# A change to a kernel

A Trainium2 kernel in Tile. Each change is traced through the code before it is run; then its result is given, and at the end why.

## The inputs

From the reference program:

~~~python
D_MODEL = 1024
BATCH = 1
SEQ = 256
DEPTH = 2
N_A_LAYERS = DEPTH // 2
N_B_LAYERS = DEPTH - N_A_LAYERS
N_DENSE_FFN = (DEPTH + 1) // 2
N_MOE_FFN = DEPTH // 2
RMS_EPS = 1e-6
ROPE_THETA = 500000.0
NEG_INF = -1e30
MLA_HEADS = 16
MLA_NOPE_DIM = 64
MLA_ROPE_DIM = 32
MLA_V_DIM = 64
MLA_Q_LORA = 384
MLA_KV_LORA = 256
MLA_QK_DIM = MLA_NOPE_DIM + MLA_ROPE_DIM
MLA_DOWN_DIM = MLA_Q_LORA + MLA_KV_LORA + MLA_ROPE_DIM
Q_BLOCK = 128
DSW_BRANCHES = ((128, 1), (512, 4), (2048, 16))
N_BR = len(DSW_BRANCHES)
DSW_HEADS = 16
DSW_HEAD_DIM = 64
DSW_ROT_DIM = DSW_HEAD_DIM // 4
DSW_WIDTH = DSW_HEADS * DSW_HEAD_DIM
DSW_BLOCK = 128
FFN_DIM = 2816
N_EXPERTS = 8
TOP_K = 2
EXPERT_DIM = 3584
kernel_name = "yoco_mla_dilated_moe_trunk"
_drawn_inputs = setup_inputs
def setup_inputs(seed: int = 0) -> dict:
    key = jax.random.key(seed)
    ks = iter(jax.random.split(key, 32))
    def w(shape, fan_in):
        return jax.random.normal(next(ks), shape, jnp.float32) * (fan_in ** -0.5)
    def gain(shape):
        return 1.0 + 0.05 * jax.random.normal(next(ks), shape, jnp.float32)
    x = jax.random.normal(next(ks), (BATCH, SEQ, D_MODEL), jnp.float32)
    offs = jax.random.randint(next(ks), (BATCH, 1), 0, 8192, dtype=jnp.int32)
    positions = offs + jnp.arange(SEQ, dtype=jnp.int32)[None, :]
    return {
        "x": x,
        "positions": positions,
        "norm_attn": gain((DEPTH, D_MODEL)),
        "norm_ffn": gain((DEPTH, D_MODEL)),
        "mla_w_down": w((N_A_LAYERS, D_MODEL, MLA_DOWN_DIM), D_MODEL),
        "mla_q_norm": gain((N_A_LAYERS, MLA_Q_LORA)),
        "mla_w_uq": w((N_A_LAYERS, MLA_Q_LORA, MLA_HEADS * MLA_QK_DIM), MLA_Q_LORA),
        "mla_kv_norm": gain((N_A_LAYERS, MLA_KV_LORA)),
        "mla_w_ukv": w((N_A_LAYERS, MLA_KV_LORA, MLA_HEADS * (MLA_NOPE_DIM + MLA_V_DIM)), MLA_KV_LORA),
        "mla_w_o": w((N_A_LAYERS, MLA_HEADS * MLA_V_DIM, D_MODEL), MLA_HEADS * MLA_V_DIM),
        "dsw_kv_norm": gain((D_MODEL,)),
        "dsw_w_kv": w((D_MODEL, 2 * N_BR * DSW_WIDTH), D_MODEL),
        "dsw_w_q": w((N_B_LAYERS, D_MODEL, N_BR * DSW_WIDTH), D_MODEL),
        "dsw_w_o": w((N_B_LAYERS, DSW_WIDTH, D_MODEL), DSW_WIDTH),
        "ffn_w_gate": w((N_DENSE_FFN, D_MODEL, FFN_DIM), D_MODEL),
        "ffn_w_up": w((N_DENSE_FFN, D_MODEL, FFN_DIM), D_MODEL),
        "ffn_w_down": w((N_DENSE_FFN, FFN_DIM, D_MODEL), FFN_DIM),
        "moe_router": w((N_MOE_FFN, D_MODEL, N_EXPERTS), D_MODEL),
        "moe_w_gate": w((N_MOE_FFN, N_EXPERTS, D_MODEL, EXPERT_DIM), D_MODEL),
        "moe_w_up": w((N_MOE_FFN, N_EXPERTS, D_MODEL, EXPERT_DIM), D_MODEL),
        "moe_w_down": w((N_MOE_FFN, N_EXPERTS, EXPERT_DIM, D_MODEL), EXPERT_DIM),
        "final_norm": gain((D_MODEL,)),
    }
def setup_inputs(seed=0):
    import zlib
    import numpy as np
    out = dict(_drawn_inputs(seed))
    spreads = {}
    factors = {}
    for name, (base, spread) in spreads.items():
        noise = np.random.default_rng([zlib.crc32(name.encode()), seed]).standard_normal(out[name].shape)
        drawn = base * np.exp(spread * noise) if base else spread * noise
        out[name] = __import__('jax').numpy.asarray(drawn.astype(out[name].dtype))
    for name, factor in factors.items():
        out[name] = (out[name] * factor).astype(out[name].dtype)
    return out
~~~

## The kernel

This version passes the check below. Parts that the changes do not touch are left out, as marked.

~~~python
import math
from collections import deque
from contextlib import ExitStack
import numpy as np
import concourse.bass as bass
import concourse.bacc as bacc
import concourse.tile as tile
from concourse import mybir
F32 = mybir.dt.float32
F32R = mybir.dt.float32r
BF16 = mybir.dt.bfloat16
I32 = mybir.dt.int32
AF = mybir.ActivationFunctionType
OP = mybir.AluOpType
AX = mybir.AxisListType
PSUM = bass.MemoryType.PSUM
P = 128
T = 256
NT = T // P
D = 1024
KD = D // P
# ... lines 22 to 32 left out
NE, ED = 8, 3584
EC = ED // 512
C_ID = 0
# ... lines 36 to 40 left out
HALVES = (slice(0, 512), slice(512, 1024))
def _constants():
# ... lines 43 to 48 left out
    for tt in range(NT):
# ... lines 50 to 59 left out
    e = np.arange(NE)
    c[:, C_TIE:C_TIE + 64] = np.where(e[None] < e[:, None], 0.0, np.finfo(np.float32).tiny).reshape(1, 64)
    for j, (half, groups) in enumerate(((ROPE // 2, (0, ROPE // 2)), (ROT // 2, (0,)))):
        f = np.power(np.float32(THETA), -np.arange(half, dtype=np.float32) * np.float32(1.0 / half))
        for s in range(0, P, 64):
            for g in groups:
# ... lines 66 to 68 left out
RS, PS = 2048, 1024
# ... lines 70 to 72 left out
class Stream:
    def __init__(self, nc):
        self.nc = nc
        self.tiles, self.pieces = [], []
# ... lines 77 to 82 left out
    def add(self, src, ks, n):
        i = len(self.tiles)
        self.tiles.append((src, sum(ks) * n))
        at = 0
        for k in ks:
            self.pieces.append((i, at, k, n))
            at += k * n
        self.left[i] = len(ks)
    def add_whole(self, src):
        self.whole.append(len(self.tiles))
        self.tiles.append((src, RS))
# ... lines 94 to 96 left out
    def give_back(self, i):
        self.free.append(self.raw.pop(i)[1])
        self.load()
    def add_raw(self, pool, n, tag="raw"):
        self.free.extend([(pool, tag)] * n)
# ... lines 102 to 110 left out
    def split(self):
        if self.n_split >= len(self.pieces):
            return False
        i, at, k, n = self.pieces[self.n_split]
# ... lines 115 to 120 left out
        self.nc.scalar.copy(wh[:, :s], t[:, at:at + s])
        self.nc.vector.tensor_sub(wl[:, :s], t[:, at:at + s], wh[:, :s].bitcast(F32))
        self.ready.append((wh, wl))
        self.n_split += 1
        self.left[i] -= 1
        if not self.left[i]:
            del self.raw[i]
            self.free.append(pool)
            self.load()
        return True
    def take(self):
        self.n_taken += 1
        while self.n_split < self.n_taken + HL - 2 and self.split():
            pass
        _, _, k, n = self.pieces[self.n_taken - 1]
        wh, wl = self.ready.popleft()
        return wh[:, :k * n].rearrange("p (k n) -> p k n", k=k), wl[:, :k * n].rearrange("p (k n) -> p k n", k=k), k
def rest_of_experts(nc, tc, a, h, parts, over, psum, sb, late, xt, ident):
    V, A, PE = nc.vector, nc.scalar, nc.tensor
    x = sb.tile([P, NT, D], F32, name="x")
    V.tensor_add(x, *parts[:2])
    V.tensor_add(x, x, parts[2])
    xT = sb.tile([P, KD, T], F32, name="xT")
    for tt in range(NT):
        for j in range(2):
            b = psum.tile([P, 512], F32, name="b4", tag="b4")
            for k in range(4):
                PE.transpose(b[:, k * P:(k + 1) * P], x[:, tt, (4 * j + k) * P:(4 * j + k + 1) * P], ident)
            V.tensor_copy(xT[:, 4 * j:4 * j + 4, tt * P:(tt + 1) * P], b.rearrange("p (k t) -> p k t", k=4))
    for e in range(NE):
        with tc.For_i(0, EC) as c:
            w = {}
            for nm in ("moe_gate", "moe_up", "moe_down"):
                src = a[nm][e, bass.ds(c, 1)].rearrange("c t p n -> p (c t) n")
                at = {"moe_gate": [(late, "raw")] * 2, "moe_up": [(xt, "xah"), (xt, "xal")]}.get(nm, [(sb, "d0"), (sb, "d1")])
                w[nm] = [pl.tile([P, RS], F32, name="raw", tag=tag) for pl, tag in at]
                for t in range(2):
                    nc.sync.dma_start(w[nm][t], src[:, t])
            for tt in range(NT):
                ps = []
                for i, nm in enumerate(("moe_gate", "moe_up")):
                    b = psum.tile([P, 512], F32, name=f"b{i}", tag=f"b{i}")
                    for k in range(KD):
                        PE.matmul(b, xT[:, k, tt * P:(tt + 1) * P], w[nm][k // 4][:, k % 4 * 512:k % 4 * 512 + 512],
                                  start=k == 0, stop=k == KD - 1)
                    ps.append(b)
                sg = sb.tile([P, 512], F32, name="sg")
                A.activation(sg, ps[0], AF.Silu)
                V.tensor_mul(sg, ps[1], sg)
                b = psum.tile([P, 512], F32, name="b2", tag="b2")
                for k in range(4):
                    PE.transpose(b[:, k * P:(k + 1) * P], sg[:, k * P:(k + 1) * P], ident)
                hT = sb.tile([P, 512], F32, name="hT")
                A.copy(hT, b)
                for n in range(2):
                    b = psum.tile([P, 512], F32, name="b3", tag="b3")
                    for k in range(4):
                        PE.matmul(b, hT[:, k * P:(k + 1) * P], w["moe_down"][n][:, k * 512:(k + 1) * 512],
                                  start=k == 0, stop=k == 3)
                    y = h[:, tt, n * 512:(n + 1) * 512]
                    V.scalar_tensor_tensor(y, b, over[:, tt, e:e + 1], y, op0=OP.mult, op1=OP.add)
def build(nc, tc, ctx, a, out):
    def pool(stack, name, bufs=1, space=None):
        kw = {} if space is None else {"space": space}
        return stack.enter_context(tc.tile_pool(name=name, bufs=bufs, reuse_waits="tile", **kw))
    const = pool(ctx, "const")
    psum = pool(ctx, "psum", 1, PSUM)
    state = pool(ctx, "state")
    gains = pool(ctx, "gains")
    tiny = pool(ctx, "tiny", 3)
    V, A, G, PE = nc.vector, nc.scalar, nc.gpsimd, nc.tensor
    S = Stream(nc)
    def add_tiles(w, n):
        per, m = w.shape[2] // n, PS // n
        for t in range(w.shape[0]):
            S.add(w[t], [min(m, per - i) for i in range(0, per, m)], n)
    w = a["w_down_q"]
    for i in range(2):
        S.add(w[0, :, i * 2 * QL:(i + 1) * 2 * QL], [2], QL)
    add_tiles(w[1:], QL)
    add_tiles(a["w_down_kv"], 288)
    for g in range(4):
        add_tiles(a["w_uq"][g:g + 1], 384)
        add_tiles(a["w_ukv"][g:g + 1], 512)
    add_tiles(a["mla_wo"], D)
    t = 0
    for n in FCH:
        for w in ("ffn_gate", "ffn_up"):
            add_tiles(a[w][t:t + KD * n // RS], n)
        t += KD * n // RS
    add_tiles(a["ffn_down"], D)
    for g in range(8):
        for w in ("dsw_k", "dsw_q", "dsw_v"):
            add_tiles(a[w][g], 384)
    add_tiles(a["dsw_wo"], D)
    order = [(e, c) for e in range(NE) for c in range(EC)]
# ... lines 217 to 225 stand in the diff
    S.halves = pool(ctx, "halves", HL)
    late = pool(ctx, "raw_late", 2)
    xt_pool = pool(ctx, "xt", 1)
    mla = ExitStack()
    mw = pool(mla, "mla_work")
    h = state.tile([P, NT, D], F32, name="h")
    xs = a["x"].rearrange("(t p) d -> p t d", p=P)
    cst = const.tile([P, C_N], F32, name="cst")
    def gain(name, pl=None, tag=None):
        src = a["gain_" + name]
        t = gains.tile([P, D], F32, name="gain") if pl is None else pl.tile([P, src.shape[0]], F32, name=tag or "gain_" + name)
        n = src.shape[0]
        nc.sync.dma_start(t[:, :n], bass.AP(tensor=src.tensor, offset=src.offset, ap=[[0, P], [1, n]]))
        return t
    nc.sync.dma_start(h[:, 0], xs[:, 0])
    nc.sync.dma_start(cst[:, :P], a["cst"][:, :P])
    gT = mw.tile([P, KD], F32, name="gT")
    nc.sync.dma_start(gT, a["gains_T"][:, :KD])
    gT2 = const.tile([P, 2, KD], F32, name="gT2")
    S.add_raw(raw, 2)
    nc.sync.dma_start(h[:, 1], xs[:, 1])
    nc.sync.dma_start(cst[:, P:], a["cst"][:, P:])
    S.add_raw(raw, 1)
    def positions(j, work):
        t = work.tile([P, T], I32, name="pos")
        src = a["positions"]
        nc.sync.dma_start(t, bass.AP(tensor=src.tensor, offset=src.offset + j * T, ap=[[0, P], [1, T]]))
        return t
    pos = positions(0, mw)
    nc.sync.dma_start(gT2.rearrange("p g k -> p (g k)"), a["gains_T"][:, KD:])
    S.add_raw(raw, RAW - 3)
    rt = const.tile([P, KD, 2 * NE], F32R, name="rt")
    ident = cst[:, C_ID:C_ID + P]
    iota = cst[:, C_IOTA:C_IOTA + P]
    half = const.tile([P, 2], F32, name="half")
    V.memset(half, -0.5)
    def bank(i, w=512):
        return psum.tile([P, 512], F32, name=f"b{i}", tag=f"b{i}")
    def mm3(o, xh, xl, wh, wl, start, stop):
        PE.matmul(o, xl, wh, start=start, stop=False)
        PE.matmul(o, xh, wh, start=False, stop=False)
        PE.matmul(o, xh, wl, start=False, stop=stop)
    def split_to(hi, lo, src):
        return A.copy(hi, src), V.tensor_sub(lo, src, hi.bitcast(F32))
    def rms(src, n, junk, eps):
        ssq = tiny.tile([P, 1], F32, name="ssq")
        A.activation(junk, src, AF.Square, accum_out=ssq)
        ms = tiny.tile([P, 1], F32, name="ms")
        V.tensor_scalar(ms, ssq, 1.0 / n, eps, op0=OP.mult, op1=OP.add)
        r = tiny.tile([P, 1], F32, name="r")
        G.tensor_tensor(r, ms, half[:, :1], op=OP.pow)
        return r
    def scaled(o, src, r, g):
        V.scalar_tensor_tensor(o, src, r, g, op0=OP.mult, op1=OP.mult)
    def to_halves(x, hi, lo, tt, classes=1):
# ... lines 281 to 286 left out
        return split_to(hi, lo, x)
    def to_T(src, xh, xl, tt, banks):
        for j, b in enumerate(banks):
            for k in range(4):
                PE.transpose(b[:, k * P:(k + 1) * P], src[:, (4 * j + k) * P:(4 * j + k + 1) * P], ident)
            ks = slice(4 * j, 4 * j + 4)
            to_halves(b.rearrange("p (k t) -> p k t", k=4), xh[:, ks], xl[:, ks], tt)
    def mean(ssq):
        ms = tiny.tile([P, 1], F32, name="ms")
        V.scalar_tensor_tensor(ms, ssq[:, :1], EPS, ssq[:, 1:], op0=OP.add, op1=OP.add)
        return ms
    def root(ms):
        r = tiny.tile([P, 1], F32, name="r")
        G.tensor_tensor(r, ms, half[:, :1], op=OP.pow)
        return r
    def square_of_h(tt, n, junk, ssq):
        A.activation(junk, h[:, tt, HALVES[n]], AF.Square, scale=1.0 / 32, accum_out=ssq[:, n:n + 1])
    def mean_of_h(tt, junks):
        ssq = tiny.tile([P, 2], F32, name="ssq2")
        for n, junk in enumerate(junks):
            square_of_h(tt, n, junk, ssq)
        return mean(ssq)
    def rms_of_h(tt, junk):
        return root(mean_of_h(tt, [junk[:, cols] for cols in HALVES]))
    def norm_T(g, dst, banks):
        with tc.high_priority():
            xn = xt_pool.tile([P, NT, D], F32, name="xn", tag="o")
            for tt in range(NT):
                r = rms_of_h(tt, xn[:, tt])
                for cols in HALVES:
                    scaled(xn[:, tt, cols], h[:, tt, cols], r, g[:, cols])
                to_T(xn[:, tt], *dst, tt, [bank(b) for b in banks[tt]])
    def gained_T(gains, banks, classes=1):
        x = xt_pool.tile([P, NT, KD, P], F32, name="xn", tag="o")
        parts = []
        with tc.high_priority():
            for tt in range(NT):
                for j, b in enumerate(banks[tt]):
                    b = bank(b)
                    for k in range(4):
                        PE.transpose(b[:, k * P:(k + 1) * P], h[:, tt, (4 * j + k) * P:(4 * j + k + 1) * P], ident)
                    parts.append((tt, slice(4 * j, 4 * j + 4), b.rearrange("p (k t) -> p k t", k=4)))
        after = ()
        for g, dst in gains:
            with ExitStack() as order:
                if after:
                    for i in after:
                        order.enter_context(tc.issue_after(i.ins))
                else:
                    order.enter_context(tc.high_priority())
                for tt, ks, b in parts:
                    V.tensor_mul(x[:, tt, ks], b, g[:, ks, None].to_broadcast([P, 4, P]))
                    after = to_halves(x[:, tt, ks], *(d[:, ks] for d in dst), tt, classes)
    def xt(name):
        return tuple(xt_pool.tile([P, KD, T], F32R, name=f"{name}{s}", tag=f"xa{s}") for s in "hl")
# ... lines 342 to 345 left out
    def proj(outs, xh, xl, kk, n, step=None, of=natural):
        c = 0
        while c < kk:
            wh, wl, k = S.take()
            for tt in range(NT):
                for i in range(k):
                    mm3(outs[tt][:, :n], of(xh, c + i, tt), of(xl, c + i, tt), wh[:, i], wl[:, i], c + i == 0, c + i == kk - 1)
# ... lines 353 to 355 left out
    def proj_T(banks, xh, xl, kk, n, step=None, taken=()):
        c, m = 0, n // P
        taken = deque(taken)
        while c < kk:
            wh, wl, k = taken.popleft() if taken else S.take()
            for j in range(m):
                o = banks[j // 2][:, j % 2 * T:j % 2 * T + T]
                cols = slice(j * P, (j + 1) * P)
                for i in range(k):
                    first = c + i == 0 and j % 2 == 0
                    last = c + i == kk - 1 and j in (m - 1, j | 1)
                    PE.matmul(o, wh[:, i, cols], xl[:, c + i], start=first, stop=False)
                    PE.matmul(o, wh[:, i, cols], xh[:, c + i], start=False, stop=False)
                    PE.matmul(o, wl[:, i, cols], xh[:, c + i], start=False, stop=last)
# ... lines 370 to 372 left out
    def out_proj(oh, ol, kk, banks, tail, step):
        ws = []
        for c in range(kk):
            step(c)
            wh, wl, _ = S.take()
            ws.append((c, wh, wl))
            if c < kk - tail:
                out_mm(oh, ol, kk, banks, ws, range(NT))
                ws = []
        for tt in range(NT):
            for n in range(2):
                out_mm(oh, ol, kk, banks, ws, [tt], [n])
                with tc.high_priority():
                    V.tensor_add(h[:, tt, n * 512:(n + 1) * 512], banks[tt][n], h[:, tt, n * 512:(n + 1) * 512])
    def out_mm(oh, ol, kk, banks, ws, tts, ns=range(2)):
        for c, wh, wl in ws:
            for tt in tts:
                for n in ns:
                    mm3(banks[tt][n], oh[:, c, tt * P:(tt + 1) * P], ol[:, c, tt * P:(tt + 1) * P],
                        wh[:, 0, n * 512:(n + 1) * 512], wl[:, 0, n * 512:(n + 1) * 512], c == 0, c == kk - 1)
    bg = deque()
    def run(n=1):
        while bg and n > 0:
            bg.popleft()()
            n -= 1
    def swapped(o, src):
        for r in range(0, P, 32):
            A.copy(o[r:r + 32], src[r ^ 32:(r ^ 32) + 32])
    zero = mw.tile([P, 512], BF16, name="zero")
    V.memset(zero, 0.0)
    b = bank(7)
    for _ in range(WARM):
# ... lines 405 to 408 left out
    for tt in range(NT):
        ms = mean_of_h(tt, [bank(2), bank(3)])
        eps0.append(mw.tile([P, 1], F32, name=f"eps{tt}"))
        V.tensor_scalar(eps0[tt], ms, EPS, None, op0=OP.mult)
        r0.append(root(ms))
    g_lora = gain("lora", mw)
    causal = mw.tile([P, T], F32, name="causal")
    nc.sync.dma_start(causal, a["masks"][:, :T])
    def angles(j, pos, co, si, work):
# ... lines 418 to 421 left out
        V.tensor_scalar(ang, ang, cst[:, C_FREQ + j:C_FREQ + j + 1], None, op0=OP.mult)
        V.tensor_scalar(ki, ang, 1.0 / (2 * math.pi), None, op0=OP.mult)
        V.tensor_copy(kf, ki)
        for part in (6.28125, 1.93500518798828125e-3, 3.01991598195675e-07):
            V.scalar_tensor_tensor(ang, kf, -part, ang, op0=OP.mult, op1=OP.add)
        V.tensor_scalar(ang, ang, 3.1415925, -3.1415925, op0=OP.min, op1=OP.max)
        V.tensor_scalar(co, ang, -1.0, None, op0=OP.mult)
        V.tensor_max(co, co, ang)
        V.tensor_scalar(co, co, -1.0, math.pi / 2, op0=OP.mult, op1=OP.add)
        A.activation(si, ang, AF.Sin)
        A.activation(co, co, AF.Sin)
# ... lines 433 to 463 left out
    for tt in range(NT):
        later.append(lora(bkv[tt][:, :KVL], KVL, g_lora[:, QL:QL + KVL], ckvT, bank(4 + tt), tt))
        src = bkv[tt][:, KVL:KVL + ROPE].rearrange("p (s d) -> p s d", s=2)
        for at in (0, 64 + ROPE // 2):
# ... lines 468 to 476 left out
        for rows, dst in zip((slice(0, 64), slice(64, P)), dsts):
# ... lines 478 to 480 left out
        for tt in range(NT):
# ... lines 482 to 489 left out
    oTh, oTl = (mw.tile([P, KD, T], F32R, name=f"oT{s}") for s in "hl")
# ... lines 491 to 493 left out
        V.tensor_tensor_reduce(pt, src, mask, scale=-scale, scalar=1e30, op0=OP.add, op1=OP.min, accum_out=neg)
        A.activation(pt, pt, AF.Exp, bias=neg, scale=-1.0, accum_out=sm)
# ... lines 496 to 565 left out
        for tt in range(NT):
# ... lines 567 to 586 left out
    fT = tuple(fw.tile([P, FK, T], F32R, name=f"fT{s}") for s in "hl")
    turns = gains.tile([P, D], F32, name="gain")
# ... lines 589 to 591 left out
    for n in FCH:
        for i in range(2):
# ... lines 594 to 598 left out
            if not i:
                sg = []
                for j, t in enumerate(b):
                    sg.append(fw.tile([P, 512], F32, name=f"sg{j}"))
                    A.activation(sg[j], t, AF.Silu)
        hb = []
        for j, t in enumerate(b):
            hb.append(fw.tile([P, 512], F32, name=f"hb{j}", bufs=2))
# ... lines 607 to 619 left out
    xq = tuple(late.tile([P, RS], F32R, name="raw").rearrange("p (k t) -> p k t", k=KD) for _ in "hl")
    masks = dx.tile([P, NT * DK], F32, name="masks")
    nc.sync.dma_start(masks, a["masks"][:, T:])
    router = dx.tile([P, KD, NE], F32, name="router")
# ... lines 624 to 628 left out
    for tt in range(NT):
        rs.append(dx.tile([P, P], F32, name=f"rs{tt}"))
        r = root(mean_of_h(tt, [bank(6), bank(7)]))
        V.tensor_copy(rs[tt], r.to_broadcast([P, P]))
    def factors():
        b = bank(3)
        for tt in range(NT):
            PE.matmul(b[:, :T].rearrange("p (c i) -> p c i", c=4)[..., tt * 32:tt * 32 + 32], rs[tt],
                      ident.rearrange("p (i c) -> p c i", c=4), start=True, stop=True)
        row = dx.tile([P, T], F32, name="row")
# ... lines 639 to 641 left out
        for tt in range(NT):
            PE.transpose(b[:, T + tt * P:T + (tt + 1) * P], row[:, tt * P:(tt + 1) * P], ident)
        V.tensor_copy(rcol, b[:, T:].rearrange("p (t n) -> p t n", t=NT)[:, :, 0])
    bg.append(factors)
    bg.append(lambda: split_to(rt[:, :, :NE], rt[:, :, NE:], router))
    dw = pool(dsw, "dsw_attn")
    oT = xt_pool.tile([P, KD, T], F32, name="oT1", tag="o")
    dsw_scale = 1.0 / math.sqrt(HD)
    rot = [0, 3]
    def rb():
        rot[0] ^= 1
        return bank(3 + rot[0])
    def next4():
        rot[1] = (rot[1] + 1) % 4
        return bank((0, 1, 2, 5)[rot[1]])
    def turned(nm, b0, b1):
        t = dw.tile([P, NBR, T], F32, name=f"d{nm}T", bufs=2)
        u = dw.tile([P, NBR, T], F32, name="dsw", bufs=2)
        parts = ((slice(0, 2), b0.rearrange("p (j t) -> p j t", j=2)), (slice(2, 3), b1[:, None, :T]))
        for js, b in parts:
# ... lines 662 to 665 left out
        hi, lo = (dw.tile([P, T], F32R, name=f"d{nm}T{x}", bufs=2) for x in "hl")
        split_to(hi, lo, t[:, 0])
        return t, hi, lo
    def dsw_pair(g):
        c = {"pt": {}, "pT": {}}
        qT, kT, v = qTs[g], kTs[g], vs[g]
        def scores(qt):
            def go():
                b = [bank(3), bank(4)] if g == 7 and qt else [bank(6), bank(7)]
                q = slice(qt * P, (qt + 1) * P)
                for n, (i, j) in enumerate(((2, 1), (1, 1), (1, 2))):
                    for s in range(2):
                        rows = slice(64 * s, 64 * s + 64)
                        PE.matmul(b[s][:, :T], qT[i][rows, q], kT[j][rows], start=n == 0, stop=n == 2)
                for j in range(2):
                    cls = slice(qt * P + 64 * j, qt * P + 64 * j + 64)
                    for br, at in ((1, T + 64 * j), (2, T + 64 - 64 * j)):
                        for s in range(2):
                            rows = slice(64 * s, 64 * s + 64)
                            PE.matmul(b[s][64 * j:64 * j + 64, at:at + 64], qT[0][rows, br, cls], kT[0][rows, br, cls],
                                      start=True, stop=True)
                neg = dw.tile([P, 2], F32, name="neg", bufs=4)
                sm = dw.tile([P, 2], F32, name="sm", bufs=4)
                for s in range(2):
                    pt = dw.tile([P, DK], F32, name="dpt", bufs=6)
                    softmax(pt, b[s][:, :DK], masks[:, qt * DK:(qt + 1) * DK], dsw_scale, neg[:, s:s + 1], sm[:, s:s + 1])
                    c["pt"][qt, s] = pt
                rc = dw.tile([P, 2], F32, name="rc", bufs=4)
                V.reciprocal(rc, sm)
                for s in range(2):
                    pt = c["pt"][qt, s]
                    V.tensor_scalar(pt, pt, rc[:, s:s + 1], None, op0=OP.mult)
            return go
        def trans(qt, s):
            def go():
                if s not in c["pT"]:
                    c["pT"][s] = dw.tile([P, 3, NT, P], F32, name="dpT", bufs=3)
                b = rb()
                for i in range(3):
                    PE.transpose(b[:, i * P:(i + 1) * P], c["pt"][qt, s][:, i * P:(i + 1) * P], ident)
                (A.copy if s else V.tensor_copy)(c["pT"][s][:, :, qt], b[:, :DK].rearrange("p (k q) -> p k q", k=3))
            return go
        def av():
            b = rb()
            rows = [slice(64 * s, 64 * s + 64) for s in range(2)]
            pT = c["pT"]
            for kt in range(NT):
                for s in range(2):
                    PE.matmul(b[rows[s], :T], v[:, kt, 0, s], pT[s][:, kt].rearrange("p a q -> p (a q)"), start=kt == 0, stop=False)
            for k in range(4):
                for s in range(2):
                    PE.matmul(b[rows[s], 64 * k:64 * k + 64], v[:, k // 2, 1 + k % 2, s], pT[s][:, 2, k // 2, rows[k % 2]],
                              start=False, stop=k == 3)
            A.copy(oT[:, g].rearrange("p (i c) -> p c i", c=4), b[:, :T].rearrange("p (c i) -> p c i", c=4))
        return [scores(0), scores(1), trans(0, 0), trans(0, 1), trans(1, 0), trans(1, 1), av]
    qTs, kTs, vs = {}, {}, {}
    for g in range(8):
        for nm, x, dsts in (("k", xkv, kTs), ("q", xq, qTs)):
            b = [next4(), next4()]
            proj_T(b, *x, KD, 384, run)
            dsts[g] = turned(nm, *b)
        b = [next4(), next4()]
        proj(b, *xkv, KD, 384, run)
        vs[g] = dw.tile([P, NT, 3, 2, HD], F32, name="dv", bufs=2)
        for tt in range(NT):
            t, f = vs[g][:, tt], b[tt][:, :384].rearrange("p (b s d) -> p b s d", b=NBR, s=2)
            r = rcol[:, tt:tt + 1]
            V.tensor_scalar(t[:64, :2], f[:64, :2], r[:64], None, op0=OP.mult)
            V.tensor_scalar(t[64:, ::2], f[64:, :2], r[64:], None, op0=OP.mult)
            A.activation(t[64:, 1], f[:64, 2], AF.Copy, scale=r[:64])
            A.activation(t[:64, 2], f[64:, 2], AF.Copy, scale=r[64:])
        bg.extend(dsw_pair(g))
    S.add_raw(late, 2)
    oTh, oTl = xt("oT")
    def step(c):
        if c >= last:
            run(99)
        split_to(oTh[:, c], oTl[:, c], oT[:, c])
        run(2)
    out_proj(oTh, oTl, KD, [[bank(0), bank(1)], [bank(2), bank(5)]], KD - last, step)
    dsw.close()
    moe = ExitStack()
    g_ffn1 = gain("ffn1")
    ms = pool(moe, "moe_state")
    work = ExitStack()
    S.add_raw(pool(work, "raw_more", RAW_MORE[1]), RAW_MORE[1])
    mo = pool(work, "moe_work")
    for x in "hl":
        S.add_raw(xt_pool, 1, f"xa{x}")
    comb = ms.tile([P, NT, NE], F32, name="comb")
    over = ms.tile([P, NT, NE], F32, name="over")
    posx = ms.tile([P, NT, NE], F32, name="posx")
    most = ms.tile([P, 1], I32, name="most")
    early = mo.tile([P, 2 * P], F32, name="early", tag="msg")
    trib, oneb = (early[:, i * 64:(i + 1) * 64].bitcast(BF16) for i in range(2))
    V.tensor_scalar(trib, iota, cst[:, C_ROW:C_ROW + 1], None, op0=OP.is_gt)
    V.memset(oneb, 1.0)
    identb = ms.tile([P, P], BF16, name="identb")
    V.tensor_copy(identb, ident)
    rw = pool(work, "route")
    tie = cst[:, C_TIE:C_TIE + 64].rearrange("p (e j) -> p e j", e=NE)
    xnT = tuple([pl.tile([P, 4, T], F32R, name=f"x{t}{s}") for pl, t in ((mo, "g"), (ms, "p"))] for s in "hl")
    xr = xt_pool.tile([P, NT, D], F32, name="xr", tag="o")
    lg = rw.tile([P, NT, NE], F32, name="lg")
    sel = rw.tile([P, NT, NE], F32, name="sel")
    selb = rw.tile([P, NT, NE], BF16, name="selb")
    urgent = tc.high_priority()
    urgent.__enter__()
    for tt in range(NT):
        r = rms_of_h(tt, xr[:, tt])
        for cols in HALVES:
            scaled(xr[:, tt, cols], h[:, tt, cols], r, g_ffn1[:, cols])
    for tt in range(NT):
        for j in range(2):
            to_T(xr[:, tt, j * 512:(j + 1) * 512], xnT[0][j], xnT[1][j], tt, [bank(((3, 4), (6, 7))[tt][j])])
        b = bank((5, 3)[tt])
        for k in range(KD):
            for i in range(2):
                PE.matmul(b[:, :2 * NE], of_halves(xnT[1 - i], k, tt), rt[:, k], start=k + i == 0, stop=k + i == KD)
        V.tensor_reduce(lg[:, tt], b[:, :2 * NE].rearrange("p (s e) -> p e s", s=2), axis=AX.X, op=OP.add)
        gt = early[:, P + tt * 64:P + tt * 64 + 64].rearrange("p (e j) -> p e j", e=NE)
        rank = rw.tile([P, NE], F32, name="rank")
        lj = lg[:, tt][:, None, :].to_broadcast([P, NE, NE])
        le = lg[:, tt][:, :, None].to_broadcast([P, NE, NE])
        V.tensor_sub(gt, lj, le)
        V.tensor_tensor(gt, gt, tie, op=OP.is_ge)
        V.tensor_reduce(rank, gt, axis=AX.X, op=OP.add)
        V.tensor_scalar(selb[:, tt], rank, 1.5, None, op0=OP.is_lt)
        V.tensor_scalar(sel[:, tt], rank, 1.5, None, op0=OP.is_lt)
    b = bank(4)
    PE.matmul(b[:, 0:NE], trib, selb[:, 0], start=True, stop=True)
    PE.matmul(b[:, NE:2 * NE], trib, selb[:, 1], start=True, stop=False)
    PE.matmul(b[:, NE:2 * NE], oneb, selb[:, 0], start=False, stop=True)
    PE.matmul(b[:, 2 * NE:3 * NE], oneb, selb[:, 0], start=True, stop=False)
    PE.matmul(b[:, 2 * NE:3 * NE], oneb, selb[:, 1], start=False, stop=True)
    V.scalar_tensor_tensor(posx, b[:, :2 * NE].rearrange("p (t e) -> p t e", t=NT), 1.0, sel, op0=OP.add, op1=OP.mult)
    V.tensor_scalar(posx, posx, -1.0, None, op0=OP.add)
    more = ms.tile([P, NE], I32, name="more")
    mf = rw.tile([P, NE], F32, name="mf")
    V.tensor_scalar(mf, b[:, 2 * NE:3 * NE], 64.5, None, op0=OP.is_gt)
    V.scalar_tensor_tensor(more, b[:, 2 * NE:3 * NE], 96.5, mf, op0=OP.is_gt, op1=OP.add)
    mf = rw.tile([P, 1], F32, name="mf1")
    V.tensor_reduce(mf, b[:, 2 * NE:3 * NE], axis=AX.X, op=OP.max)
    V.tensor_copy(most, mf)
    urgent.__exit__(None, None, None)
    def weights_of_experts():
        m1 = rw.tile([P, NT], F32, name="m1")
        V.tensor_reduce(m1, lg, axis=AX.X, op=OP.max)
        ex = rw.tile([P, NT, NE], F32, name="ex")
        V.tensor_sub(ex, lg, m1[:, :, None].to_broadcast([P, NT, NE]))
        A.activation(ex, ex, AF.Exp)
        V.tensor_mul(ex, ex, sel)
        den = rw.tile([P, NT], F32, name="den")
        V.tensor_reduce(den, ex, axis=AX.X, op=OP.add)
        V.reciprocal(den, den)
        V.tensor_mul(comb, ex, den[:, :, None].to_broadcast([P, NT, NE]))
        V.tensor_scalar(over, posx, P - 0.5, None, op0=OP.is_gt)
        V.tensor_mul(over, over, comb)
    xg, ohT = {}, {}
    def slots(e, dt=BF16, tag="oh"):
        oh = mo.tile([P, NT * P], dt, name="oh", tag=tag).rearrange("p (t s) -> p t s", t=NT)
        for tt in range(NT):
# ... lines 828 to 848 stand in the diff
            parts.extend(ms.tile([P, NT, D], BF16, name=f"xp{s}") for s in "hl")
            parts.append(xr.rearrange("p t d -> p (t d)").bitcast(BF16).rearrange("p (t d s) -> p t d s", t=NT, s=2)[..., 1])
        x = xr[:, tt, HALVES[n]]
        for t in parts[:2]:
            A.copy(t[:, tt, HALVES[n]], x)
            V.tensor_sub(x, x, t[:, tt, HALVES[n]])
    def free_raw(pools, dt=F32R):
        i = next(i for i, x in enumerate(S.free) if x[0] in pools)
        pl, tag = S.free[i]
        del S.free[i]
        return pl.tile([P, RS], dt, name="raw", tag=tag)
    fin = {}
    def final_half(n):
        if not fin:
            for nm in ("gain", "o", "junk"):
                fin[nm] = free_raw((raw,), F32).rearrange("p (t d) -> p t d", t=NT)
            src = a["gain_final"]
            nc.sync.dma_start(fin["gain"][:, 0], bass.AP(tensor=src.tensor, offset=src.offset, ap=[[0, P], [1, D]]))
            fin["ssq"] = ms.tile([P, NT, 2], F32, name="fin_ssq")
        for tt in range(NT):
# ... lines 869 to 952 stand in the diff
    gh = ms.tile([P, NT, 512], F32, name="xph")
# ... lines 954 to 983 stand in the diff
        return tc.issue_after(last.ins) if last else ExitStack()
    for i in range(n + 2):
        e, c = order[i] if i < n else (None, None)
        todo = {}
        if i >= 2:
            e2, c2 = order[i - 2]
            todo.setdefault(e2, []).append(lambda g, i=i, c2=c2: down_b(c2, g, hT_b[i - 2], w[i - 2, "down"]))
# ... lines 991 to 1018 stand in the diff
        if i < n:
            give_back(i, "gu")
# ... lines 1021 to 1031 stand in the diff
                last = down(c1, hT_a.pop(i - 1), ya, w[i - 1, "down"])
            if c1 == EC - 1:
                y[e1] = returned(ya)
        if i < n:
            with behind():
                hT_a[i], last = turned_a(sg_a.pop(i))
            sg_b[i] = hidden_b()
            run(1)
    work.close()
    many = nc.values_load(most[0:1, 0:1], min_val=0, max_val=T)
    with tc.If(many > P):
        rest = ExitStack()
        rest_of_experts(nc, tc, a, h, [*parts[:2], xr], over, psum, pool(rest, "rest"), late, xt_pool, ident)
        rest.close()
        final_half(0)
    final_half(1)
    moe.close()
    od = out.rearrange("(t p) d -> p t d", p=P)
    rs = [root(mean(fin["ssq"][:, tt])) for tt in range(NT)]
    for tt, r in enumerate(rs):
        x, y = (fin["o"][:, tt, cols] for cols in HALVES)
        A.activation(x, x, AF.Copy, scale=r)
        A.dma_start(od[:, tt, HALVES[0]], x)
        scaled(y, h[:, tt, HALVES[1]], r, fin["gain"][:, 0, HALVES[1]])
        nc.sync.dma_start(od[:, tt, HALVES[1]], y)
def _rows(w, n, per):
    kk, nn = w.shape
    return w.reshape(kk // P // per, per, P, nn // n, n).transpose(3, 0, 2, 1, 4).reshape(nn // n, kk // P // per, P, per * n)
def _inputs(x, positions, norm_attn, norm_ffn, mla_w_down, mla_q_norm, mla_w_uq, mla_kv_norm, mla_w_ukv, mla_w_o,
            dsw_kv_norm, dsw_w_kv, dsw_w_q, dsw_w_o, ffn_w_gate, ffn_w_up, ffn_w_down, moe_router, moe_w_gate,
            moe_w_up, moe_w_down, final_norm):
    n = {}
    n["x"] = x[0]
    n["positions"] = np.stack([positions.reshape(T), positions.reshape(64, 4).T.reshape(T)])
    n["cst"], n["masks"] = _constants()
    n["gains_T"] = np.concatenate([g.reshape(KD, P).T for g in (norm_attn[0], dsw_kv_norm, norm_attn[1])], 1)
    n["gain_ffn0"], n["gain_ffn1"] = norm_ffn[0], norm_ffn[1]
    n["gain_lora"] = np.concatenate([mla_q_norm[0], mla_kv_norm[0]])
    n["gain_final"] = final_norm
    n["router"] = _rows(moe_router[0], NE, KD)[0, 0]
# ... lines 1072 to 1080 left out
    n["mla_wo"] = _rows(mla_w_o[0], D, 2)[0]
    n["dsw_wo"] = _rows(dsw_w_o[0], D, 2)[0]
    for nm, w in (("ffn_gate", ffn_w_gate[0]), ("ffn_up", ffn_w_up[0])):
        cuts = np.cumsum([0] + FCH)
        n[nm] = np.concatenate([_rows(w[:, lo:hi], hi - lo, RS // (hi - lo))[0] for lo, hi in zip(cuts, cuts[1:])])
    n["ffn_down"] = _rows(ffn_w_down[0], D, 2)[0]
    turned = np.concatenate([np.arange(ROT // 2), np.arange(ROT, 40), np.arange(ROT // 2, ROT), np.arange(40, HD)])
    def heads(w, cols=slice(None)):
        w = w.reshape(D, NBR, 8, 2, HD)[..., cols].transpose(0, 2, 1, 3, 4).reshape(D, NBR * DH * HD)
        return _rows(w, 384, 4)
    kv = dsw_w_kv.reshape(D, 2, NBR * DH * HD)
    n["dsw_k"], n["dsw_v"], n["dsw_q"] = heads(kv[:, 0], turned), heads(kv[:, 1]), heads(dsw_w_q[0], turned)
    for nm, w in (("moe_gate", moe_w_gate), ("moe_up", moe_w_up)):
        n[nm] = np.stack([_rows(w[0, e], 512, 4) for e in range(NE)])
    n["moe_down"] = moe_w_down[0].reshape(NE, EC, 4, P, 2, 512).transpose(0, 1, 4, 3, 2, 5).reshape(NE, EC, 2, P, RS)
    return n
def kernel(**inputs):
# ... lines 1098 to 1101 left out
    out = nc.dram_tensor("out", (T, D), F32, kind="ExternalOutput").ap()
# ... lines 1103 to 1105 left out
    return r.results[0]["out"].reshape(1, T, D)
~~~

## The check

Each version is built for the chip and then run in the instruction-level simulator with its race detector on. The run must end, and the outputs must be finite and agree with the reference within bounds. A version can fail by a data race, a semaphore race, a deadlock, NaN or inf, wrong values, a read of memory that it has not written, or a refusal by the build. The simulator fills memory that was never written with NaN and refuses most reads of bytes that still belong to an earlier tile. Tile gives a tile its slot at its first write; tiles of one tag take their slots in the order in which the code first writes them, while other ready work may be reordered; a deadlock over slots is found when the kernel is built. The race detector takes semaphore waits and drains, with what follows from them, as order. Queue order serves between TensorE's matmuls and transposes, except in the row-tile case below; on another engine it does not order a compute instruction's write after an earlier compute instruction's read, whatever the distance. It also counts as data races, when nothing orders them, two engines on one PSUM bank and 32-partition quadrant, reads included; two matmuls from different row tiles of one tiling mode into one bank and quadrant; and two Pool instructions in which different Q7 cores both read or both write the same 16 partitions, the cores being counted from each operand's start partition. A wait on an engine's compute instruction covers its earlier compute instructions. Most reads of SBUF or PSUM bytes last written under another tensor's name are refused, padding included.

## Change 1, to the kernel above

~~~diff
--- before.py
+++ after.py
@@ -217,9 +217,11 @@
     for i, (e, c) in enumerate(order):
         if not i:
             add_tiles(a["moe_gate"][e, c], 512)
-        for nm, at in (("moe_gate", i), ("moe_up", i + 1), ("moe_down", i)):
-            for t in range(2 if at else 0):
-                S.add_whole(a[nm][order[i - 1] if nm == "moe_down" else (e, c)][t])
+        for t in range(2):
+            for nm in ("moe_gate", "moe_up")[not i:]:
+                S.add_whole(a[nm][e, c][t])
+        for t in range(2 if i else 0):
+            S.add_whole(a["moe_down"][order[i - 1]][t])
     for t in range(2):
         S.add_whole(a["moe_down"][order[-1]][t])
     raw = pool(ctx, "raw", RAW)
@@ -828,21 +830,20 @@
             V.tensor_scalar(oh[:, tt], iota, posx[:, tt, e:e + 1], None, op0=OP.is_equal)
         return oh
     def slots_T(e, oh):
-        b = bank(5)
+        b = bank(1)
         for tt in range(NT):
             PE.matmul(b[:, tt * P:(tt + 1) * P], oh[:, tt], identb, start=True, stop=True)
         ohT[e] = mo.tile([P, T], F32R, name="ohT", bufs=2)
         A.copy(ohT[e], b[:, :T])
-    def gather(e, xs, oh):
-        xg[e] = mo.tile([P, KD, P], F32, name="xg" + "hl"[e % 2])
+    def gather(e, xs, oh, j, b):
+        if not j:
+            xg[e] = mo.tile([P, KD, P], F32, name="xg" + "hl"[e % 2])
         of = [(x, tt) for x in xs for tt in range(NT)]
-        for j in range(2):
-            b = bank((5, 3)[j])
-            for i in range(4):
-                for n, (x, tt) in enumerate(of):
-                    PE.matmul(b[:, i * P:(i + 1) * P], x[:, tt, (4 * j + i) * P:(4 * j + i + 1) * P], oh[:, tt],
-                              start=n == 0, stop=n == len(of) - 1)
-            A.copy(xg[e][:, 4 * j:4 * j + 4], b.rearrange("p (k s) -> p k s", k=4))
+        for i in range(4):
+            for n, (x, tt) in enumerate(of):
+                PE.matmul(b[:, i * P:(i + 1) * P], x[:, tt, (4 * j + i) * P:(4 * j + i + 1) * P], oh[:, tt],
+                          start=n == 0, stop=n == len(of) - 1)
+        A.copy(xg[e][:, 4 * j:4 * j + 4], b.rearrange("p (k s) -> p k s", k=4))
     parts = []
     def part(tt, n):
         if not parts:
@@ -869,84 +870,6 @@
             square_of_h(tt, n, fin["junk"][:, tt, HALVES[n]], fin["ssq"][:, tt])
             if not n:
                 G.tensor_mul(fin["o"][:, tt, HALVES[n]], h[:, tt, HALVES[n]], fin["gain"][:, 0, HALVES[n]])
-    guB, tB, yB = bank(2), bank(4), bank(7)
-    for b in (guB, tB, yB):
-        V.memset(b, 0.0)
-    def group(g):
-        return slice(64 + 32 * g, 96 + 32 * g)
-    def columns(w, k, q):
-        return w[k // 4][:, k % 4 * 512 + q * 256:k % 4 * 512 + q * 256 + 256]
-    def gate_up(e, gu, ws):
-        for i, w in ws:
-            for k in range(KD):
-                for q in range(2):
-                    x = PE.matmul(gu[64 * q:64 * q + 64, i * 256:(i + 1) * 256], xg[e][:, k, :64], columns(w, k, q),
-                              start=i + k == 0, stop=i == 1 and k == KD - 1, skip_group_check=True)
-        return x
-    def gate_up_b(e, g, ws):
-        for k in range(KD):
-            for i, w in ws:
-                for q in range(2):
-                    at = 64 * i + 32 * q
-                    PE.matmul(guB[at:at + 32, g * 256:(g + 1) * 256], xg[e][:, k, group(g)], columns(w, k, q),
-                              start=g + k == 0, stop=k == KD - 1, skip_group_check=True)
-    def hidden(gu):
-        sg = mo.tile([P, 256], F32, name="sg", bufs=2)
-        A.activation(sg, gu[:, :256], AF.Silu)
-        V.tensor_mul(sg, gu[:, 256:], sg)
-        return sg
-    def hidden_b():
-        sg = mo.tile([P, 512], F32, name="msg")
-        A.activation(sg[64:], guB[:64], AF.Silu)
-        V.tensor_mul(sg[64:], guB[64:], sg[64:])
-        return sg
-    def turned_a(sg):
-        b = bank(3)
-        for j in range(2):
-            x = PE.transpose(b[:, j * P:(j + 1) * P], sg[:, j * P:(j + 1) * P], ident)
-        t = mo.tile([P, 256], F32, name="hTa", bufs=2)
-        V.tensor_copy(t, b[:, :256])
-        return t.rearrange("p (j q s) -> p q j s", j=2, q=2), x
-    def turn_b(g, sg):
-        for j in range(2):
-            at = g * P + j * 64
-            PE.transpose(tB[:, at:at + 64], sg[64:, g * 256 + j * P:g * 256 + (j + 1) * P], ident[64:, 64:])
-    def turned_b():
-        t = mo.tile([P, 256], F32, name="hTb")
-        A.copy(t, tB[:, :256])
-        return t.rearrange("p (g j q s) -> p g q j s", g=2, j=2, q=2)
-    def down(c, hT, y, w):
-        for kt in range(4):
-            for n in range(2):
-                x = PE.matmul(y[64 * n:64 * n + 64], hT[:, kt // 2, kt % 2], w[n][:, kt * 512:(kt + 1) * 512],
-                          start=c + kt == 0, stop=c == EC - 1 and kt == 3, skip_group_check=True)
-        return x
-    def down_b(c, g, hT, w):
-        for kt in range(4):
-            for q in range(4):
-                at = kt * 512 + q % 2 * 256
-                PE.matmul(yB[32 * q:32 * q + 32, g * 256:(g + 1) * 256], hT[:, g, kt // 2, kt % 2], w[q // 2][:, at:at + 256],
-                          start=g + c + kt == 0, stop=c == EC - 1 and kt == 3, skip_group_check=True)
-    def returned(y):
-        f = gains.tile([P, D], F32, name="gain")
-        for n, cols in enumerate(HALVES):
-            (V.tensor_copy if n else A.copy)(f[:64, cols], y[64 * n:64 * n + 64])
-        return f
-    def scatter(e, f):
-        for q in range(4):
-            for g in range(2):
-                (V.tensor_copy if g else A.copy)(f[group(g), q * 256:(q + 1) * 256], yB[32 * q:32 * q + 32, g * 256:(g + 1) * 256])
-        for n, cols in enumerate(HALVES):
-            ye = mo.tile([P, 2, 512], F32R, name="ye")
-            split_to(ye[:, 0], ye[:, 1], f[:, cols])
-            for tt in range(NT):
-                b = bank((5, 3)[tt])
-                for i in range(2):
-                    PE.matmul(b, ohT[e][:, tt * P:(tt + 1) * P], ye[:, i], start=i == 0, stop=i == 1)
-                x = h[:, tt, cols]
-                V.scalar_tensor_tensor(x, b, comb[:, tt, e:e + 1], x, op0=OP.mult, op1=OP.add)
-            if e == NE - 1 and not n:
-                final_half(0)
     gb = [bank(0), bank(1)]
     proj(gb, *xnT, KD, 512, of=of_halves)
     S.add_raw(S.halves, HL, "w")
@@ -954,30 +877,115 @@
     for tt in range(NT):
         A.copy(gh[:, tt], gb[tt])
     oh = slots(0, F32, "msg")
-    gather(0, [xr], oh)
-    def gate_of_all(o, slots, q, first):
-        for tt in range(NT):
-            PE.matmul(o, oh[:, tt, slots], gh[:, tt, q * 256:(q + 1) * 256], start=first and tt == 0, stop=False, skip_group_check=True)
+    for j in range(2):
+        gather(0, [xr], oh, j, bank((5, 3)[j]))
+    guB, yB, turns = [bank(2), bank(4)], [bank(7), bank(5)], bank(3)
+    for b in (*guB, *yB, turns):
+        V.memset(b, 0.0)
+    def group(g):
+        return slice(64 + 32 * g, 96 + 32 * g)
+    def rows(w, k):
+        return w[k // 4][:, k % 4 * 512:k % 4 * 512 + 512]
+    def quadrant(g, i, part):
+        at = 64 * (g ^ part) + 32 * i
+        return slice(at, at + 32)
+    def gate_up(e, gu, ws):
+        for k in range(KD):
+            for i, w in ws:
+                x = PE.matmul(gu[64 * i:64 * i + 64], xg[e][:, k, :64], rows(w, k), start=k == 0, stop=k == KD - 1)
+        return x
+    def gate_up_b(e, g, ws):
+        for k in range(KD):
+            for i, w in ws:
+                PE.matmul(guB[g][quadrant(g, i, k % 2)], xg[e][:, k, group(g)], rows(w, k), start=k < 2, stop=k >= KD - 2)
+    def hidden(gu):
+        sg = mo.tile([P, 512], F32, name="sg")
+        A.activation(sg[64:], gu[:64], AF.Silu)
+        V.tensor_mul(sg[64:], gu[64:], sg[64:])
+        return sg
+    def added(o, other, b, g):
+        own, of = (slice(64 * x, 64 * x + 64) for x in (g, 1 - g))
+        A.copy(other[own], b[of])
+        V.tensor_add(o[own], b[own], other[own])
+    def hidden_b():
+        t = mo.tile([P, 512], F32, name="msg")
+        u = mo.tile([P, 512], F32, name="ub")
+        for g in range(2):
+            added(t, u, guB[g], g)
+            gate, up = (quadrant(g, i, 0) for i in range(2))
+            A.activation(u[up], t[gate], AF.Silu)
+            V.tensor_mul(t[gate], t[up], u[up])
+        return t
+    def turned_a(sg):
+        for j in range(4):
+            x = PE.transpose(turns[:, j * 64:j * 64 + 64], sg[64:, j * P:(j + 1) * P], ident[64:, 64:])
+        t = mo.tile([P, 256], F32, name="hTa", bufs=2)
+        V.tensor_copy(t, turns[:, :256])
+        return t.rearrange("p (j s) -> p j s", j=4), x
+    def turn_b(g, sg):
+        at = 64 * g
+        for j in range(4):
+            PE.transpose(turns[:, 256 + g * P + j * 32:256 + g * P + j * 32 + 32], sg[at:at + 32, j * P:(j + 1) * P],
+                         ident[at:at + 32, at:at + 32])
+    def turned_b():
+        t = mo.tile([P, 256], F32, name="hTb")
+        A.copy(t, turns[:, 256:])
+        return t.rearrange("p (g j s) -> p g j s", g=2, j=4)
+    def down(c, hT, y, w):
+        for kt in range(4):
+            for n in range(2):
+                x = PE.matmul(y[64 * n:64 * n + 64], hT[:, kt], w[n][:, kt * 512:(kt + 1) * 512],
+                              start=c + kt == 0, stop=c == EC - 1 and kt == 3)
+        return x
+    def down_b(c, g, hT, w):
+        for kt in range(4):
+            for n in range(2):
+                PE.matmul(yB[g][quadrant(g, n, kt % 2)], hT[:, g, kt], w[n][:, kt * 512:(kt + 1) * 512],
+                          start=c == 0 and kt < 2, stop=c == EC - 1 and kt >= 2)
+    def returned(y):
+        f = gains.tile([P, D], F32, name="gain")
+        for n, cols in enumerate(HALVES):
+            (V.tensor_copy if n else A.copy)(f[:64, cols], y[64 * n:64 * n + 64])
+        return f
+    def returned_b(f):
+        u = mo.tile([P, 512], F32, name="ub")
+        for g in range(2):
+            own = slice(64 * g, 64 * g + 64)
+            A.copy(u[own], yB[g][64 - 64 * g:128 - 64 * g])
+            for n, cols in enumerate(HALVES):
+                q = quadrant(g, n, 0)
+                V.tensor_add(f[group(g), cols], yB[g][q], u[q])
+    def scatter(e, f, n, tt, ye={}):
+        cols = HALVES[n]
+        if not tt:
+            ye[0] = mo.tile([P, 2, 512], F32R, name="ye")
+            split_to(ye[0][:, 0], ye[0][:, 1], f[:, cols])
+        b = bank(1)
+        for i in range(2):
+            PE.matmul(b, ohT[e][:, tt * P:(tt + 1) * P], ye[0][:, i], start=i == 0, stop=i == 1)
+        x = h[:, tt, cols]
+        V.scalar_tensor_tensor(x, b, comb[:, tt, e:e + 1], x, op0=OP.mult, op1=OP.add)
+        if e == NE - 1 and tt and not n:
+            final_half(0)
     slots_T(0, slots(0))
     bg.extend(lambda tt=tt, n=n: part(tt, n) for tt in range(NT) for n in range(2))
     groups, w, held, sg_a, sg_b, hT_a, hT_b, y = {}, {}, {}, {}, {}, {}, {}, {}
-    def take(i, what, n=2):
+    def take(i, what, n):
         got = [S.take_whole() for _ in range(n)]
-        held.setdefault((i, what), []).extend(j for j, _ in got)
+        held[i, what] = [j for j, _ in got]
         return [t for _, t in got]
     def give_back(i, what):
         for j in held.pop((i, what)):
             S.give_back(j)
-    def count(e):
-        groups[e] = nc.tensor.value_load(more[0:1, e:e + 1], min_val=0, max_val=2)
     def where_more(e, todo):
         with tc.If(groups[e] > 0):
             for f in todo:
                 f(0)
-        with tc.If(groups[e] > 1):
-            for f in todo:
-                f(1)
-    count(0)
+            with tc.If(groups[e] > 1):
+                for f in todo:
+                    f(1)
+    for e in range(NE):
+        groups[e] = nc.tensor.value_load(more[0:1, e:e + 1], min_val=0, max_val=2)
     n = len(order)
     last = None
     def behind():
@@ -991,28 +999,32 @@
         if 1 <= i <= n:
             todo.setdefault(order[i - 1][0], []).append(lambda g, i=i: turn_b(g, sg_b[i - 1]))
         if i < n:
-            ws = [(0, take(i, "gu"))] if i else []
-            ws.append((1, take(i, "gu")))
-            gu = bank(i % 2)
-            if not i:
-                for q in range(2):
-                    gate_of_all(gu[64 * q:64 * q + 64, :256], slice(64), q, True)
+            gu = bank(0)
+            if i:
+                got = take(i, "gu", 4)
+                ws = [(0, got[::2]), (1, got[1::2])]
+            else:
+                ws = [(1, take(i, "gu", 2))]
+                for tt in range(NT):
+                    PE.matmul(gu[:64], oh[:, tt, :64], gh[:, tt], start=tt == 0, stop=tt == NT - 1)
                 def first_b(g):
-                    for q in range(2):
-                        gate_of_all(guB[32 * q:32 * q + 32, g * 256:(g + 1) * 256], group(g), q, g == 0)
+                    for tt in range(NT):
+                        PE.matmul(guB[g][quadrant(g, 0, tt)], oh[:, tt, group(g)], gh[:, tt], start=True, stop=True)
                 todo[0] = [first_b]
             with behind():
                 last = gate_up(e, gu, ws)
             sg_a[i] = hidden(gu)
             todo.setdefault(e, []).append(lambda g, e=e, ws=ws: gate_up_b(e, g, ws))
-            if c == EC - 1 and e + 1 < NE:
-                oh = slots(e + 1)
-                gather(e + 1, parts, oh)
-                count(e + 1)
-            if not c and e:
-                slots_T(e, oh)
             if i == 2:
                 weights_of_experts()
+            if e + 1 < NE and c >= EC - 2:
+                if c == EC - 2:
+                    oh = slots(e + 1)
+                gather(e + 1, parts, oh, c - (EC - 2), bank(1))
+            else:
+                if not c and e:
+                    slots_T(e, oh)
+                run(1)
         for e1, fs in todo.items():
             with behind():
                 where_more(e1, fs)
@@ -1021,11 +1033,15 @@
         if i >= 2:
             give_back(i - 2, "down")
             if c2 == EC - 1:
-                scatter(e2, y.pop(e2))
+                f = y.pop(e2)
+                returned_b(f)
+                bg.extend(lambda e2=e2, f=f, n=n, tt=tt: scatter(e2, f, n, tt) for n in range(2) for tt in range(NT))
+                if e2 == NE - 1:
+                    run(99)
         if 1 <= i <= n:
             hT_b[i - 1] = turned_b()
             e1, c1 = order[i - 1]
-            w[i - 1, "down"] = take(i - 1, "down")
+            w[i - 1, "down"] = take(i - 1, "down", 2)
             if c1 == 0:
                 ya = bank(6)
             with behind():
~~~

### Trace

1. Hunks in order.
- Stream order: gate and up go in per half `t`, then the two down halves of `order[i - 1]`.
- `slots_T` moves from bank 5 to bank 1. `gather` does one half `j` per call, into a bank passed in.
- The old `guB, tB, yB = bank(2), bank(4), bank(7)` and its helpers go. New: `guB` on banks 2 and 4, `yB` on 7 and 5, `turns` on 3, all memset.
- `sg` becomes [P,512] with one buffer, `ub` is new, `scatter` is cut into four calls on bank 1, and helpers are added, among them `quadrant`, `added` and `returned_b`.
- All eight `value_load`s come first, and the second `tc.If` is nested.
- Loop: `gu = bank(0)`, gathers at c=5 and c=6, scatters queued on `bg`.

2. Does the take order still match the stream? At i=0, `[not i:]` is `[1:]`, so only up halves 0 and 1 are added; `take(i, "gu", 2)` takes them. At i=1 the stream adds gate0, up0, gate1, up1, down(0)0, down(0)1. The loop takes 4, and `got[::2]` is the gate pair while `got[1::2]` is the up pair; then `take(i - 1, "down", 2)`. At i=n=56 only down(55) is left, added by the trailing loop. The count held and the `give_back` points are as before: `gu` after the conditional work of its own i, `down` two trips later. They agree.

3. Gate and up for the 64 main slots. `gu[64 * i:64 * i + 64]` puts gate on partitions 0–63 and up on 64–127, each with `start=k == 0`. The two groups sit in different quadrants, and the PSUM page of the Trainium skill makes groups in different quadrants of one bank independent. At i=0 the gate half comes from `oh` × `gh` over two tt, start and stop set. `hidden` writes `sg[64:]` and reads nothing else of `sg`. `turned_a` transposes `sg[64:, ...]` with `ident[64:, 64:]`, four blocks of 64 columns, so `hT[:, kt]` holds hidden rows kt*128+p. That is the `moe_down` layout (`reshape(NE, EC, 4, P, 2, 512)`).

4. Extra groups. `quadrant(0,0,0)`=0, (0,1,0)=32, (0,0,1)=64, (0,1,1)=96; for g=1 the halves swap. `start=k < 2` opens part 0 at k=0 and part 1 at k=1, each in its own quadrant; `stop=k >= KD - 2` closes at k=6 and 7. Does any start clear another's bits? No, quadrants and banks differ. The first trip's gate uses `quadrant(g, 0, tt)` for the two tt as two parts, and `added` sums them. In `added`, for g=1, own=64:128 and of=0:64: ScalarE moves the other half to `other[64:]`, and VectorE adds PSUM and SBUF at the same partitions. Then Silu goes from gate 64:96 to `u[96:128]`, and `V.tensor_mul(t[gate], t[up], u[up])` has both SBUF inputs starting at 96, so the VectorE two-quadrant hang condition is absent.

5. `down_b`: start only at c=0 with kt 0 and 1; later c accumulate; stop at c=6 with kt 2 and 3. `returned_b` adds the other half and writes `f[group(g), cols]` for both n. With `returned`'s `f[:64]`, all 128 rows × 1024 columns are written before `scatter` splits `f`.

6. When the conditions are false, `guB`, `yB` and `turns` are still read. The four `guB`/`yB` banks and `turns` are memset under these same tiles, so the reads are finite; unused slots are zero columns of `ohT`. No NaN source appears.

7. Does dropping `skip_group_check=True` meet a group check? The printed `av` interleaves groups on `rows[0]` and `rows[1]` of one bank without the flag and passes. The new groups are likewise whole-quadrant and each is stopped before it is read. Groups over several trips close at c=6. This closes on that form.

8. Row tiles into bank 3. `turn_b(0)` uses rows 0–31, `turn_b(1)` rows 64–95: one tiling mode, different row tiles, and both write all four quadrants of `turns`. Nothing on another engine separates them. Run the order. At i=1 the list is turn_b, gate_up_b; f(0) gives turn_b(0), gate_up_b(0), then the nested If gives turn_b(1). At c=2: down_b(0), turn_b(0), gate_up_b(0), down_b(1), turn_b(1). At c=0 of a later expert: down_b(0), turn_b(0), down_b(1), turn_b(1). At c=1 the new expert has turn_b, gate_up_b. In each case at least 8 matmuls with 128 contraction rows lie between, another mode using every row group. Queue order serves from turn_b(0) to them and from them to turn_b(1), and the TensorE page says matmuls start and complete in program order. The nested If is a unit, traced behind the f(0) work. `turned_a` is a 64-row mode with full matmuls around it. It closes, though by this thin chain, and only matters if some expert exceeds 96 tokens.

9. Banks shared by engines. In `turns`, VectorE reads columns 0–255 and ScalarE 256–511, while TensorE writes either part. All are accesses of one tensor, and same-bank pairs of two engines within a tensor are serialised by the framework. `guB` and `yB` reads are covered alike.

10. Slots. `gains` has one buffer: `f` is allocated at c=0 of e+1, queued at c=1, and its four scatters run one at c=1, two at c=2, one at c=3; the next `f` comes an expert later. `ohT` has two buffers: scatter(e) ends before `slots_T(e + 2)`. `oh` is made at c=5, used at 5, 6 and the next 0. `ub` is written by `returned_b` then `hidden_b` in code order. Bank 1 serves gather, slots_T and scatter in turn, each evacuated. Banks 3 and 5 have no other allocator in the printed loop. `parts` drains in i=0 and i=1, ahead of the gather at i=5. For e=7, `run(99)` at i=57 drains all four, and `final_half(0)` follows both tt of n=0.

11. Names: `turns` is rebound after every `turned` call; the generator's `n` does not touch the outer `n`.

12. Space and registers: `sg` stays 2048 bytes and `ub` adds 2048 in `mo`; the pool constants are left out, so no total can be formed. Eight TensorE register values now live together; the Trainium skill does not give that limit. Both remain open and small.

13. Weighing: arithmetic, flags, slots and stream order agree. The riskiest new access is `turn_b(1)` into `turns` from another row tile, closed by the full-row `gate_up_b` or `down_b` matmuls between. Residual risks are that race, then space or registers at build. The forecast is a pass.

Verdict before the run: it passes the check (chance of passing: 66 in 100).

### Result

The version failed with a data race.

~~~text
PsumBankConflict: PSUM bank conflict (core 0): PE WRITE(b3_6490) and the earlier PE WRITE(b3_6490) both use PSUM bank 5, partitions 0-31, and nothing orders them: the earlier instruction is PE instruction #5176 and engine PE is only synchronized with PE instructions through #5172. PSUM collision: two Tensor Engine matmuls from different row tiles (stationary operands at SBUF partitions 0 and 64, tiling mode 32x128) write the same PSUM bank quadrant (partitions 0-127 and 0-127) without ordering. The PE array runs different row tiles of one tiling mode concurrently; on trn2 this is NRT error 1004 (PSUM_COLLISION) at 4 or more fp32 columns per matmul and silently wrong sums at 1-2 columns.
Prior Instruction I-9383 :  PE Matmult out=[dt.float32@b3_6490_set+352:[[512, 128], [1, 32]]] in=[dt.float32@cst_86_set:[[323, 32], [1, 32]], dt.float32@msg_9331_set+384:[[512, 32], [1, 128]]] start_tensor_calc=True stop_tensor_calc=True is_transpose=True tile_size=(32, 128) tile_position=(0, 0)  update:S[PE_49]+=4
Current Instruction I-9401 :  PE Matmult out=[dt.float32@b3_6490_set+384:[[512, 128], [1, 32]]] in=[dt.float32@cst_86_set+20736:[[323, 32], [1, 32]], dt.float32@msg_9331_set+32768:[[512, 32], [1, 128]]] start_tensor_calc=True stop_tensor_calc=True is_transpose=True tile_size=(32, 128) tile_position=(64, 0) 
~~~

## Trying a fix

The message names two transposes into `b3_6490`, which is `turns`. I-9383 writes column 352 = 256 + 96, so it is `turn_b(0)` at j=3, from SBUF partition 0. I-9401 writes column 384 = 256 + 128, so it is `turn_b(1)` at j=0, from partition 64. Both are 32x128 mode, row tiles (0, 0) and (64, 0), and both write all four quadrants. The change set this off by placing group 1 at `at = 64 * g`. Step 8 saw the pair and relied on the full-row matmuls between; PE is synchronized only through #5172, before #5176, so those do not order it. A repair needs one row tile for both groups or another bank; the loop uses all eight banks. A full-row matmul against 32 identity columns selects the same rows. The other writers of loop banks use 128 rows, or always rows 64 to 127.

~~~diff
--- before.py
+++ after.py
@@ -926,6 +926,6 @@
         at = 64 * g
         for j in range(4):
-            PE.transpose(turns[:, 256 + g * P + j * 32:256 + g * P + j * 32 + 32], sg[at:at + 32, j * P:(j + 1) * P],
-                         ident[at:at + 32, at:at + 32])
+            PE.matmul(turns[:, 256 + g * P + j * 32:256 + g * P + j * 32 + 32], sg[:, j * P:(j + 1) * P],
+                      ident[:, at:at + 32], start=True, stop=True)
     def turned_b():
         t = mo.tile([P, 256], F32, name="hTb")
~~~

Both groups now use the one full row tile, so queue order serves between their writes. Output shape and columns stay the same. The matmul also reads the unselected rows of `sg`; `added` writes all 128 from memset or computed PSUM, so zero times them is zero, not NaN. `turned_a` stays a 64-row mode. An ordinary FP32 product with ones should keep the values within bounds. The remaining risk is a second fault hidden behind this race. Chance of passing: 82 in 100.

The patched version passed the check.

The run confirms that one row tile for both groups clears the race, and that the values stay within bounds; the patched version was not run on a chip. The patch cures the fault and gives up only the 32-row transposes and any overlap of their row tiles. "A repair needs one row tile for both groups or another bank" is too narrow: a semaphore wait between the two row tiles would order them too.

## Why change 1 failed

The deciding rule stands in the check, and the Trainium skill's PSUM page also states it: different row tiles may not write one bank unsynchronised. The check adds that queue order does not count between matmuls from different row tiles of one tiling mode into one bank and quadrant. Before the change, `turn_b` used `sg[64:]` for both groups, one row tile.

An overlap would harm trn2. Whether the intervening matmuls always prevent it on a chip is not run and not settled by the pages.

The trace in hindsight. Step 8 found the exact pair, then closed it wrongly: "Queue order serves from turn_b(0) to them and from them to turn_b(1)". It assumed that intervening full-row matmuls carry order from one row tile to the other. The check takes semaphore waits and drains as order, and the PSUM page puts the synchronisation on software. Program-order start and completion, cited from the TensorE page, is not such a wait: that page also measures row tiles starting about 4 ns apart.

Step 8 itself recorded that "Nothing on another engine separates them". With `at = 64 * g` and one `turns` bank, that was enough for a finding. Its count of at least 8 matmuls between holds: 16 in a c=1 trip, 8 in a c=0 trip of a later expert.

Step 13 repeated the closure. Step 6's "zero columns of `ohT`" should read zero rows, since the partitions of `ohT` are the slots; its conclusion stands. The space and register doubts of step 12 were not borne out, since the patched version passed with `ub` and all eight register values.

To carry over. When transposes or matmuls of one tiling mode take operands of under 128 rows from different row tiles, and their outputs share a PSUM bank and quadrant, look for a wait or drain between the row tiles. Matmuls queued in between do not count as one for this check.
